# A change to a kernel

A Trainium2 kernel in raw Bass. Each change is traced through the code before it is run; then its result is given, and at the end why.

## The inputs

From the reference program:

~~~python
D_MODEL = 1024
BATCH = 1
SEQ = 256
DEPTH = 1
DEC_BATCH = 8
DEC_SEQ = 1
PAST_LEN = 2048
PAGE_SIZE = 128
POOL_WIDTH = 1024
POOL_WINDOWS = (2, 4, 8, 16)
POOL_GROUPS = len(POOL_WINDOWS)
POOL_GROUP_WIDTH = POOL_WIDTH // POOL_GROUPS
POOL_BUF = max(POOL_WINDOWS) - 1
RET_HEADS = 4
RET_QK_DIM = D_MODEL // RET_HEADS
RET_V_DIM = 2 * D_MODEL // RET_HEADS
RET_QK_WIDTH = RET_HEADS * RET_QK_DIM
RET_V_WIDTH = RET_HEADS * RET_V_DIM
RET_CHUNK = 128
ROPE_BASE = 10000.0
IN_SIZES = (POOL_WIDTH, RET_QK_WIDTH, RET_QK_WIDTH, RET_V_WIDTH, RET_V_WIDTH, D_MODEL, D_MODEL)
IN_WIDTH = sum(IN_SIZES)
IN_SPLITS = tuple(int(s) for s in np.cumsum(IN_SIZES)[:-1])
N_EXPERTS = 32
TOP_K = 4
D_EXPERT = D_MODEL
SWIGLU_LIMIT = 7.0
SWIGLU_ALPHA = 1.702
N_MOD = 6
EPS = 1e-6
kernel_name = "pool_retention_moe_adaln_decode_step"
_drawn_inputs = setup_inputs
def setup_inputs(seed: int = 0) -> dict:
    key = jax.random.key(seed)
    ks = jax.random.split(key, 24)
    f32 = jnp.float32
    D, E, F = D_MODEL, N_EXPERTS, D_EXPERT
    def nrm(k, shape, scale):
        return jax.random.normal(k, shape, f32) * scale
    return {
        "x_prompt": nrm(ks[0], (BATCH, SEQ, D), 1.0),
        "x_sample": nrm(ks[1], (DEC_BATCH, DEC_SEQ, D), 1.0),
        "c_prompt": nrm(ks[2], (BATCH, D), 1.0),
        "c_sample": nrm(ks[3], (DEC_BATCH, D), 1.0),
        "state_pool": nrm(ks[4], (DEPTH, DEC_BATCH, POOL_BUF, POOL_WIDTH), 1.0),
        "state_ret": nrm(ks[5], (DEPTH, DEC_BATCH, RET_HEADS, RET_QK_DIM, RET_V_DIM), 1.0),
        "w_ada": nrm(ks[6], (DEPTH, D, N_MOD * D), 0.5 * D ** -0.5),
        "b_ada": nrm(ks[7], (DEPTH, N_MOD * D), 0.02),
        "norm1_g": 1.0 + nrm(ks[8], (DEPTH, D), 0.1),
        "w_in": nrm(ks[9], (DEPTH, D, IN_WIDTH), D ** -0.5),
        "w_pool": nrm(ks[10], (DEPTH, POOL_GROUPS, POOL_GROUP_WIDTH, POOL_GROUP_WIDTH), POOL_GROUP_WIDTH ** -0.5),
        "pool_scale": 1.0 + nrm(ks[11], (DEPTH, POOL_WIDTH), 0.1),
        "w_up_pool": nrm(ks[12], (DEPTH, POOL_WIDTH, D), POOL_WIDTH ** -0.5),
        "w_up_ret": nrm(ks[13], (DEPTH, RET_V_WIDTH, D), RET_V_WIDTH ** -0.5),
        "w_out": nrm(ks[14], (DEPTH, D, D), D ** -0.5),
        "norm2_g": 1.0 + nrm(ks[15], (DEPTH, D), 0.1),
        "w_router": nrm(ks[16], (DEPTH, D, E), D ** -0.5),
        "b_router": nrm(ks[17], (DEPTH, E), 0.01),
        "w_expert_in": nrm(ks[18], (DEPTH, E, D, 2 * F), D ** -0.5),
        "b_expert_in": nrm(ks[19], (DEPTH, E, 2 * F), 0.01),
        "w_expert_out": nrm(ks[20], (DEPTH, E, F, D), F ** -0.5),
        "b_expert_out": nrm(ks[21], (DEPTH, E, D), 0.01),
        "final_norm_g": 1.0 + nrm(ks[22], (D,), 0.1),
    }
def setup_inputs(seed=0):
    import zlib
    import numpy as np
    out = dict(_drawn_inputs(seed))
    spreads = {}
    factors = {'pool_scale': 2.763, 'b_router': 7.716, 'b_expert_in': 29.991, 'b_expert_out': 36.611}
    for name, (base, spread) in spreads.items():
        noise = np.random.default_rng([zlib.crc32(name.encode()), seed]).standard_normal(out[name].shape)
        drawn = base * np.exp(spread * noise) if base else spread * noise
        out[name] = __import__('jax').numpy.asarray(drawn.astype(out[name].dtype))
    for name, factor in factors.items():
        out[name] = (out[name] * factor).astype(out[name].dtype)
    return out
~~~

## The kernel

This version passes the check below. Parts that the changes do not touch are left out, as marked.

~~~python
from contextlib import ExitStack
import numpy as np
import concourse.bass as bass
from concourse import mybir
F32 = mybir.dt.float32
F32R = mybir.dt.float32r
BF16 = mybir.dt.bfloat16
U32 = mybir.dt.uint32
I32 = mybir.dt.int32
ALU = mybir.AluOpType
ACT = mybir.ActivationFunctionType
AX = mybir.AxisListType.X
P = 128
D = 1024
KC = D // P
TP, TS = 256, 8
T = TP + TS
NB = 1 + TS
COL = 512
HEADS, QK, VD = 4, 256, 512
# ... lines 21 to 24 left out
BUF = 15
E = 32
TOPK = 4
# ... lines 28 to 46 left out
SLOTS = 32
SIDES = P // SLOTS
QUARTER = D // SIDES
OVERS = 8
ITEMS = E + T * TOPK // SLOTS
# ... lines 52 to 57 stand in the diff
CONST = {}
_at = 0
for _name, _w in [("ident", P), ("iota", P), ("selc", T), ("iota3", 3 * E), ("slotval", 3), ("over", 8), ("eye96", 36),
# ... lines 61 to 86 left out
    put("iota", np.tile(np.arange(P), (P, 1)))
# ... lines 88 to 96 left out
    return t
def trunk_kernel(nc, x_prompt, x_sample, c_prompt, c_sample, state_pool, state_ret, w_ada, b_ada, norm1_g, w_in,
# ... lines 99 to 104 stand in the diff
        top = [(nc.sbuf_base + 63) // 64 * 64]
        def at(name, shape, offset, dt=F32):
            return nc.alloc_sbuf_tensor_at(name, shape, dt, offset=offset)
        def size(shape, dt=F32):
            return (int(np.prod(shape[1:])) * (2 if dt == BF16 else 4) + 31) // 32 * 32
        def new(name, shape, dt=F32):
            t = at(name, shape, top[0], dt)
            top[0] += size(shape, dt)
            return t
# ... lines 114 to 126 left out
        ring_at = top[0]
# ... lines 128 to 132 left out
        v_at = top[0]
# ... lines 134 to 169 left out
        top[0] = work
# ... lines 171 to 176 left out
        top[0] = work + (G0 + 16) * T * 4
# ... lines 178 to 181 left out
        onehot = at("onehot", [P, 3, TOPK, E], top[0])
        act = new("act", [2 * SLOTS, COL])
        product = at("product", [P, 3, TOPK, E], top[0])
# ... lines 185 to 190 stand in the diff
        sh_sample = new("sh_sample", [TS, D])
        lin = at("lin", [2 * SLOTS, COL], h_at)
        assert top[0] <= v_at
        rows_at = top[0] = v_at
        rows = new("rows", [P, 3, D])
        assert top[0] <= v_at + 12544
        top[0] = v_at + 12544
# ... lines 198 to 200 left out
        cum_i = new("cum_i", [P, E], I32)
        item_due = new("item_due", [E, ITEMS + 1])
        item_e = new("item_e", [P, ITEMS + 1])
        item_live = new("item_live", [P, ITEMS + 1])
        item_base = new("item_base", [P, ITEMS + 1])
# ... lines 206 to 224 stand in the diff
        sw = new("sw", [NB, E])
        up_a = at("up_a", [P, T], top[0])
        up_b = at("up_b", [P, T], top[0] + size([P, T]))
        picked = new("picked", [P, 3, P])
# ... lines 229 to 234 stand in the diff
        idxf = new("idxf", [P, 3, 8])
        wk = new("wk", [P, 3, TOPK])
# ... lines 237 to 240 left out
        bias_out = new("bias_out", [96, SLOTS], BF16)
# ... lines 242 to 244 left out
        sh_q = new("sh_q", [P, QUARTER])
        assert top[0] <= nc.sbuf_usable_end, (top[0], nc.sbuf_usable_end)
        b_full = at("b_full", [96, 2 * D], v_at + 16384)
# ... lines 248 to 254 stand in the diff
            a, w = CONST[name]
            return ct[0:rows, a:a + w]
        ident = const("ident")
# ... lines 258 to 266 left out
        def sem(name):
            return ctx.enter_context(nc.semaphore(name))
# ... lines 269 to 300 left out
        up_ready, up_taken = sem("up_ready"), sem("up_taken")
        out_ready, x1_ready = sem("out_ready"), sem("x1_ready")
        dve_step = sem("dve_step")
        route_in, bias_in, mask_sum = sem("route_in"), sem("bias_in"), sem("mask_sum")
# ... lines 305 to 311 stand in the diff
        bias_split = sem("bias_split")
        counted, items_summed, dues_ready, dues_summed, xg_taken = sem("counted"), sem("items_summed"), sem("dues_ready"), sem("dues_summed"), sem("xg_taken")
        moe_loaded = [sem(f"moe_loaded{s}") for s in range(CHUNKS)]
        chunk_used = [sem(f"chunk_used{s}") for s in range(CHUNKS)]
        picked_ready, slots_ready, slots_taken = sem("picked_ready"), sem("slots_ready"), sem("slots_taken")
# ... lines 317 to 328 stand in the diff
            order += [("in", n - ADA_FIRST), ("ada", n)]
        shared = len(order)
# ... lines 331 to 336 left out
        def spot(i):
            half = slice(4 * (i % 2), 4 * (i % 2) + 4)
# ... lines 339 to 349 left out
        def _(sp):
            def columns(w, c):
                return w.rearrange("(k p) n -> p k n", p=P)[:, :, c * COL:(c + 1) * COL]
            def fetch(i):
                s = slot_of(i)
                users = [m for m in range(i) if slot_of(m) == s]
                if users:
                    before, m = order[users[-1]]
# ... lines 358 to 361 left out
                kind, n = order[i]
# ... lines 363 to 448 left out
        def _(pe):
# ... lines 450 to 544 left out
            def retained(h, half):
# ... lines 546 to 551 left out
                for c in (2 * half, 2 * half + 1):
# ... lines 553 to 555 left out
                    cols = slice(h * VD + c * P, h * VD + (c + 1) * P)
# ... lines 557 to 682 left out
                    mm = nc.tensor.matmul(ps[0:n, 7, t * E:(t + 1) * E], const("selc", NB)[:, t0:t0 + n], sw[:], start=True, stop=True)
# ... lines 684 to 699 left out
            for j in range(2):
                b0, b1 = ((ring[0], vslot), (ring[2], ring[1]))[j]
                for m in range(4):
# ... lines 703 to 719 left out
                        shifts_routed()
# ... lines 721 to 727 stand in the diff
                pe.wait_ge(xs_sample, k + 1)
# ... lines 729 to 775 left out
            def items_due():
                pe.wait_ge(dues_ready, 1)
# ... lines 778 to 800 stand in the diff
                    if first and t < 2:
# ... lines 802 to 807 left out
                mm.then_inc(xg_ready, 1)
            def pick(q, e):
# ... lines 810 to 813 left out
                mm.then_inc(slots_ready, 1)
# ... lines 815 to 819 left out
            def side(bank, g):
                return ps[SLOTS * g:SLOTS * (g + 1), bank, :]
            def biases(q):
                pe.wait_ge(bias_sel_ready, q + 1)
                pe.wait_ge(hidden_taken, 2 * q + 2)
                for g in range(SIDES):
                    nc.tensor.matmul(side(0, g), bias_sel[:], bsplit[:, g * COL:(g + 1) * COL], start=True, stop=False)
            def hidden(j, e):
                pe.wait_ge(moe_loaded[j], e * 16 + 16)
                w = moe_ring[j][:].rearrange("p k n -> p (k n)").rearrange("p (a n) -> p a n", a=2)
                for a in range(2):
                    for g in range(SIDES):
                        mm = nc.tensor.matmul(side(0, g), xgT[:, a, j * SLOTS:(j + 1) * SLOTS], w[:, a, g * COL:(g + 1) * COL],
                                              start=False, stop=(j == 3 and a == 1))
                mm.then_inc(chunk_used[j], 1)
            def turn_hidden(q):
                pe.wait_ge(act_ready, q + 1)
                pe.sem_inc(paced, 1)
                for a in range(4):
# ... lines 839 to 846 stand in the diff
                    nc.tensor.matmul(side(2, g)[:, 0:QUARTER], bias_out[:], bsplit_out[:, g * QUARTER:(g + 1) * QUARTER], start=True, stop=False)
                pe.wait_ge(act_taken, q + 1)
                for h in range(2):
                    pe.wait_ge(moe_loaded[4 + h], e * 16 + 16)
                    w = moe_ring[4 + h][:].rearrange("p k n -> p (k n)").rearrange("p (a n) -> p a n", a=4)
                    for a in range(4):
                        for g in range(SIDES):
                            mm = nc.tensor.matmul(side(2, g)[:, 0:QUARTER], actT[:, a, h * SLOTS:(h + 1) * SLOTS], w[:, a, g * QUARTER:(g + 1) * QUARTER],
                                                  start=False, stop=(h == 1 and a == 3))
                    mm.then_inc(chunk_used[4 + h], 1)
# ... lines 857 to 860 left out
            pe.wait_ge(xgT_ready, 1)
            hidden(0, 0)
            items_due()
            hidden(1, 0)
# ... lines 865 to 879 stand in the diff
                biases(q)
                pe.wait_ge(xgT_ready, q + 1)
                hidden(0, e)
                turn_hidden(q - 1)
                hidden(1, e)
                outward(q - 1, before)
                gather(q + 1)
# ... lines 887 to 907 stand in the diff
        @block.scalar
        def _(act_e):
# ... lines 910 to 929 left out
            def modulate(h, scale, shift0, count):
                act_e.wait_ge(normed, count)
                for k in range(KC):
                    nc.scalar.activation(h[:, k, 0:TP], h[:, k, 0:TP], ACT.Identity, bias=modT[:, shift0 + k, 0:1],
                                         scale=scale[:, k, 0:1]).then_inc(h_ready, 1)
            act_e.wait_ge(x_copied, KC)
            squares(0)
            for g in range(2):
                act_e.wait_ge(pool_turned, g + 1)
                for k in range(4):
                    mv = nc.scalar.copy(extS[:, 4 * g + k, :, 0:BUF], ps[:, 2 + g, k * 120:(k + 1) * 120].rearrange("p (b t) -> p b t", t=BUF))
                mv.then_inc(pool_copied, 1)
            modulate(hT, scale1, 0, 1)
            def take_keys():
                act_e.wait_ge(late_const, 16)
                for g in range(4):
                    t, hp = g // 2, g % 2
                    act_e.wait_ge(k_turned, g + 1)
                    for h in (2 * hp, 2 * hp + 1):
                        nc.scalar.activation(kdec[:, t, h * QK:(h + 1) * QK], ps[:, V_TURNED[g], (h % 2) * QK:(h % 2 + 1) * QK], ACT.Copy,
                                             scale=const("kdecay")[:, t * HEADS + h:t * HEADS + h + 1]).then_inc(k_copied, 1)
# ... lines 951 to 961 left out
            def make_outer(n):
# ... lines 963 to 966 left out
                for c in range(2):
                    nc.scalar.activation(outer[:, n % 2, c, :], ps[:, 4 + n % 2, :], ACT.Copy,
                                         scale=projT[:, K0 + 2 * h + c, TP + b:TP + b + 1]).then_inc(outer_ready, 1)
# ... lines 970 to 1022 left out
            for k in range(KC):
# ... lines 1024 to 1026 left out
                nc.scalar.activation(xs[:, k, 0:TP], xT[:, k, 0:TP], ACT.Copy, scale=scale2[:, k, 0:1]).then_inc(xs_ready, 1)
# ... lines 1028 to 1031 left out
            for t in range(2):
                for h in range(2):
                    nc.scalar.activation(rows[:, t, h * COL:(h + 1) * COL], ps[:, 2 * t + h, :], ACT.Copy, scale=rstd3[:, t:t + 1]).then_inc(rows_ready, 1)
            act_e.wait_ge(exp_in, 1)
            nc.scalar.activation(wk[:], wk[:], ACT.Exp).then_inc(exp_out, 1)
            act_e.sem_inc(eo_taken, 1)
# ... lines 1038 to 1049 stand in the diff
                act_e.wait_ge(act_turned, q + 1)
# ... lines 1051 to 1071 stand in the diff
                nc.scalar.activation(small[:, 5 + t:6 + t], small[:, 5 + t:6 + t], ACT.Sqrt).then_inc(std_ready, 1)
            act_e.wait_ge(std_ready, 3)
# ... lines 1074 to 1081 left out
        def _(dve):
            done = [0]
            def step(ins):
                done[0] += 1
                ins.then_inc(dve_step, 1)
                dve.wait_ge(dve_step, done[0])
            tt, ts, stt, cp = nc.vector.tensor_tensor, nc.vector.tensor_scalar, nc.vector.scalar_tensor_tensor, nc.vector.tensor_copy
            step(nc.vector.memset(cT[:], 0.0))
            dve.wait_ge(c_turned, 1)
            cp(cT[:, :, 0:NB], ps[:, 7, 0:KC * NB].rearrange("p (k n) -> p k n", n=NB)).then_inc(c_copied, 1)
            dve.wait_ge(vec_turned, 1)
            cp(vecT[:], ps[:, 6, 0:72]).then_inc(vec_copied, 1)
            def norm(h, base):
                dve.wait_ge(sq_summed, base + KC)
                ts(rstd[:], ps[:, 6, 0:T], 1.0 / D, EPS, ALU.mult, ALU.add).then_inc(var_ready, 1)
# ... lines 1097 to 1099 left out
            def modulate_samples(h, scale, shift0):
                step(tt(h[:, :, TP:T], h[:, :, TP:T], scale[:, :, 1:NB], ALU.mult))
                tt(h[:, :, TP:T], h[:, :, TP:T], modT[:, shift0:shift0 + KC, 1:NB], ALU.add).then_inc(samples_ready, 1)
# ... lines 1103 to 1204 left out
            def split_low(i):
                rest, cols = vtok[0:TS, 2, i * D:(i + 1) * D], slice(i * D, (i + 1) * D)
# ... lines 1207 to 1241 left out
            cp(projT[:, V0:V0 + 16, TP:T], ps[:, 6, 0:16 * TS].rearrange("p (c t) -> p c t", t=TS)).then_inc(so_copied, 1)
            for h in range(HEADS):
                dve.wait_ge(o_squared, h + 1)
                step(tt(o_sq[h % 2][:, 0:2, :], o_sq[h % 2][:, 0:2, :], o_sq[h % 2][:, 2:4, :], ALU.add))
                tt(o_sq[h % 2][:, 0, :], o_sq[h % 2][:, 0, :], o_sq[h % 2][:, 1, :], ALU.add).then_inc(o_added, 1)
            dve.wait_ge(o_summed, HEADS)
            ts(o_rs[:], ps[:, 4:8, 0:T], 1.0 / VD, EPS, ALU.mult, ALU.add).then_inc(var_ready, 1)
            def take_pool_branch(first, end):
                for n in range(first, end):
                    dve.wait_ge(up_ready, n + 1)
                    dve.wait_ge(gate_taken, 4 * (IN_BLOCKS - PLAIN))
                    tt(projT[:, U0 + n, :], ps[:, n % 4, 0:T], projT[:, GA0 + n, :], ALU.mult).then_inc(up_taken, 1)
# ... lines 1254 to 1267 left out
            dve.sem_inc(o_normed, 1)
            take_pool_branch(4, KC)
            dve.wait_ge(up_taken, KC)
            for n in range(KC):
# ... lines 1272 to 1274 left out
                dve.sem_inc(up_taken, 1)
                if n == 1:
                    dve.wait_ge(shift_routed, 1)
                    tt(sw[:], ps[0:NB, 4, 0:E], rbias[0:NB], ALU.add).then_inc(sw_ready, 1)
# ... lines 1279 to 1285 stand in the diff
                    dve.wait_ge(spread_rows, 1)
                    step(cp(rb[:, 0:2, :], ps[:, 7, 0:2 * E].rearrange("p (t e) -> p t e", t=2)))
                    step(cp(rb[0:TS, 2, :], ps[0:TS, 7, 2 * E:3 * E]))
                    dve.sem_inc(rb_taken, 1)
            dve.wait_ge(bias_split, 1)
            for n in range(KC):
# ... lines 1292 to 1296 left out
                tt(xT[:, n, TP:T], xT[:, n, TP:T], up_a[:, 0:TS], ALU.add).then_inc(x1_ready, 1)
                dve.wait_ge(x1_ready, n + 1)
                tt(xs[:, n, TP:T], xT[:, n, TP:T], scale2[:, n, 1:NB], ALU.mult).then_inc(xs_sample, 1)
            dve.wait_ge(xs_used, KC)
            cp(lt[:, 0:T], ps[0:2 * E, 6, 0:T]).then_inc(lt_ready, 1)
            dve.wait_ge(lt_turned, 1)
            turned = ps[:, 5, 0:6 * E].rearrange("p (t e) -> p t e", t=3)
            ts(rstd3[:], turned[:, :, E], 1.0 / D, EPS, ALU.mult, ALU.add).then_inc(var_ready, 1)
            dve.wait_ge(std_ready, 3)
            step(nc.vector.reciprocal(rstd3[:], rstd3[:]))
            dve.sem_inc(rstd3_ready, 1)
# ... lines 1308 to 1312 left out
            dve.sem_inc(exp_in, 1)
# ... lines 1314 to 1321 left out
            dve.sem_inc(mask_sum, 1)
# ... lines 1323 to 1325 left out
            dve.sem_inc(hidden_taken, 2)
            for t in range(3):
                ts(picked[:, t, :], const("slot"), rankm[:, t, 0:1], None, ALU.is_equal).then_inc(picked_ready, 1)
            for h in range(2):
                cols = slice(h * COL, (h + 1) * COL)
                stt(rows[0:TS, 2, cols], ps[0:TS, (7, 4)[h], :], rstd3[0:TS, 2:3], sh_sample[:, cols], ALU.mult, ALU.add).then_inc(last_rows_ready, 1)
# ... lines 1332 to 1335 left out
            dve.sem_inc(items_summed, 1)
            dve.wait_ge(xg_ready, 1)
            tt(xg[:], ps[:, 1, 0:QUARTER], sh_q[:], ALU.add).then_inc(xg_taken, 1)
# ... lines 1339 to 1352 stand in the diff
            step(tt(wk[:], wk[:], each(wsum[:], TOPK), ALU.mult))
            step(tt(product[:], onehot[:], wk[:].unsqueeze(3).broadcast_to(shape), ALU.mult))
            step(nc.vector.tensor_reduce(slot_v[:, :, :, 1], product[:].rearrange("p t k e -> p t e k"), AX, ALU.add))
# ... lines 1356 to 1359 left out
            step(tt(item_e[:], ps[:, 1, DUES:DUES + ITEMS + 1], item_live[:], ALU.mult))
            step(cp(item_i[:], item_e[:]))
# ... lines 1362 to 1400 stand in the diff
                ts(glu_l[:], lin[:], LIMIT, -LIMIT, ALU.min, ALU.max).then_inc(glu_step, 1)
                dve.wait_ge(glu_ready, q + 1)
                dve.sem_inc(hidden_taken, 1)
                dve.wait_ge(glu_step, 2 * q + 1)
                stt(glu_l[:], glu_l[:], 1.0, glu_g[:], ALU.add, ALU.mult).then_inc(glu_step, 1)
# ... lines 1406 to 1416 stand in the diff
            def finish_rows(t):
                n = TILES[t][1]
# ... lines 1419 to 1428 stand in the diff
            finish_rows(1)
# ... lines 1430 to 1432 left out
        def _(pool):
            done = [0]
            def step(ins):
                done[0] += 1
                ins.then_inc(pool_step, 1)
                pool.wait_ge(pool_step, done[0])
            tt, ts, cp = nc.gpsimd.tensor_tensor, nc.gpsimd.tensor_scalar, nc.gpsimd.tensor_copy
            pool.wait_ge(h_ready, KC)
            pool.dma_start(ct[:, EARLY_W:CONST_W], consts[:, EARLY_W:CONST_W]).then_inc(late_const, 16)
            for g in range(8):
                pool.dma_start(b_rows[g // 4][GROUP * (g % 4):GROUP * (g % 4 + 1)],
                               b_ada[:, 2 * D + g * COL:2 * D + (g + 1) * COL].broadcast_to([GROUP, COL])).then_inc(rows_biased, 16)
# ... lines 1445 to 1460 left out
            pool.sem_inc(pool_done, 1)
# ... lines 1462 to 1466 left out
            for g in range(4):
                kind, half = g // 2, g % 2
                pool.dma_start(kept_rows[kind, :, half * COL:(half + 1) * COL], mod_stage[1 + kind][GROUP * (2 + half):GROUP * (2 + half) + NB]).then_inc(rows_kept, 16)
# ... lines 1470 to 1472 left out
            cp(sel_split[:], const("sel", 96)).then_inc(split_prepared, 1)
# ... lines 1474 to 1482 left out
            pool.dma_start(sh_first[:], kept_rows[0, 0:1].broadcast_to([TS, D])).then_inc(rows_back, 16)
            for g in range(SIDES):
# ... lines 1485 to 1490 stand in the diff
            for i in range(3):
                pool.dma_start(b_full_out[32 * i:32 * i + 32], b_expert_out[0]).then_inc(bias_in, 16)
            pool.dma_start(routew[:], w_router[0].rearrange("(k p) e -> p k e", p=P)).then_inc(route_in, 16)
            pool.dma_start(rbias[:], b_router.broadcast_to([P, E])).then_inc(route_in, 16)
            pool.wait_ge(bias_in, 96)
            for full, dst in ((b_full[:, 0:D], bsplit[:, 0:D]), (b_full[:, D:2 * D], bsplit[:, D:2 * D]), (b_full_out[:], bsplit_out[:])):
# ... lines 1497 to 1500 left out
                step(cp(high, b_part[:]))
                step(cp(dst[32:64], high[32:64]))
# ... lines 1503 to 1534 stand in the diff
_OUTS = [(1, TP, D), (TS, 1, D), (1, 1, BUF, D), (1, 1, HEADS, QK, VD), (1, TS, BUF, D), (1, TS, HEADS, QK, VD)]
# ... lines 1536 to 1551 left out
~~~

## The check

Each version is built for the chip and then run in the instruction-level simulator with its race detector on. The run must end, and the outputs must be finite and agree with the reference within bounds. A version can fail by a data race, a semaphore race, a deadlock, NaN or inf, wrong values, a read of memory that it has not written, or a refusal by the build. The simulator fills memory that was never written with NaN and refuses most reads of bytes that still belong to an earlier tile.

## Change 1, to the kernel above

~~~diff
--- before.py
+++ after.py
@@ -52,6 +52,8 @@
 SLOT_STEPS = 2
 DUES, BASES = 264, 384
 ACC = 4
+FED_SLOTS, FED_ROWS, FED_OUT, FED_SAMPLES, FED_LAST, FED_ALL = 1, 3, 4, 5, 7, 8
+SUM_NEXT, SUM_LAST, SUM_SAMPLES, SUM_ALL = 2, 3, 4, 5
 CHUNKS = 6
 GAMMA = [float(np.exp(np.log(np.float32(1) - np.float32(2) ** np.float32(-5 - h)))) for h in range(HEADS)]
 TILES = [(0, P), (P, P), (TP, TS)]
@@ -99,6 +101,7 @@
                  w_pool, pool_scale, w_up_pool, w_up_ret, w_out, norm2_g, w_router, b_router, w_expert_in,
                  b_expert_in, w_expert_out, b_expert_out, final_norm_g, consts,
                  y_prompt, y_sample, new_pool_prompt, new_ret_prompt, new_pool_sample, new_ret_sample):
+    moe_rows = nc.dram_tensor("moe_rows", (T, D), F32, kind="Internal").ap()
     kept_rows = nc.dram_tensor("kept_rows", (2, NB, D), F32, kind="Internal").ap()
     ctx = ExitStack()
     with ctx:
@@ -185,6 +188,7 @@
         glu_g = new("glu_g", [2 * SLOTS, COL])
         glu_l = new("glu_l", [2 * SLOTS, COL])
         glu_s = new("glu_s", [2 * SLOTS, COL])
+        ostage = new("ostage", [SLOTS, D])
         assert top[0] <= h_at
         top[0] = h_at
         sh_first = new("sh_first", [TS, D])
@@ -206,19 +210,19 @@
         item_i = new("item_i", [P, ITEMS + 1], I32)
         assert top[0] <= v_at + 14848
         top[0] = v_at + 14848
+        gate_side = new("gate_side", [P, QUARTER])
+        gate_sample = new("gate_sample", [SIDES * TS, QUARTER])
         out_rows = new("out_rows", [P, QUARTER])
         gated = new("gated", [P, QUARTER])
         slot_rows = new("slot_rows", [P, TP])
         slot_samples = new("slot_samples", [P, SIDES * TS])
         sample_sum = new("sample_sum", [SIDES * TS, QUARTER])
-        slots_f = new("slots_f", [P, ITEMS + 2])
+        slot_f = new("slot_f", [P, 1])
+        last_i = new("last_i", [P, 1], I32)
         zero_h = new("zero_h", [SLOTS, COL], BF16)
-        slots_w = new("slots_w", [P, ITEMS + 1])
         assert top[0] <= v_at + 27136
         top[0] = v_at + 27136
-        gate_side = new("gate_side", [P, QUARTER])
-        gate_sample = new("gate_sample", [SIDES * TS, QUARTER])
-        top[0] = v_at + 27136 + size([NB, D])
+        gate_rows = new("gate_rows", [NB, D])
         g_final = new("g_final", [P, D])
         lt = new("lt", [2 * E, 3 * P])
         rb = new("rb", [P, 3, E])
@@ -229,6 +233,9 @@
         bias_sel = new("bias_sel", [96, SLOTS], BF16)
         slot_v = new("slot_v", [P, 3, E, 2])
         rankm = new("rankm", [P, 3, E])
+        slot_u = new("slot_u", [P, 1], U32)
+        slots_u = new("slots_u", [P, ITEMS + 1], U32)
+        slots_w = new("slots_w", [P, ITEMS + 1])
         logits = new("logits", [P, 3, E])
         top8 = new("top8", [P, 3, 8])
         idx8 = new("idx8", [P, 3, 8], U32)
@@ -248,7 +255,8 @@
         b_full_out = at("b_full_out", [96, D], work + (G0 + 16) * T * 4)
         b_part = at("b_part", [96, D], work + G0 * T * 4)
         b_half = at("b_half", [96, D], work + G0 * T * 4 + size([96, D]), BF16)
-        y_out = [at(f"y_out{t}", [P, D], rows_at + 4096 * t) for t in range(3)]
+        y_out = [at(f"y_out{t}", [P, D], ring_at + 4096 * t) for t in range(3)]
+        y_in = [at(f"y_in{t}", [P, D], rows_at + 4096 * t) for t in range(2)]
         y_sq = [at(f"y_sq{t}", [P, D], ring_at + 12288 + 4096 * t) for t in range(3)]
         ps = ctx.enter_context(nc.psum_tensor("ps", [P, 8, 512], F32))
         def const(name, rows=P):
@@ -305,7 +313,7 @@
         routes_ready, exp_in, exp_out, ranked = sem("routes_ready"), sem("exp_in"), sem("exp_out"), sem("ranked")
         rows_biased, rows_kept, rows_back, shift_routed, sw_ready = sem("rows_biased"), sem("rows_kept"), sem("rows_back"), sem("shift_routed"), sem("sw_ready")
         spread_rows, rb_taken, late_in = sem("spread_rows"), sem("rb_taken"), sem("late_in")
-        out_bias_ready = sem("out_bias_ready")
+        moe_cleared, out_bias_ready = sem("moe_cleared"), sem("out_bias_ready")
         xs_ready, xs_sample, xs_used = sem("xs_ready"), sem("xs_sample"), sem("xs_used")
         lt_ready, lt_turned, rstd3_ready = sem("lt_ready"), sem("lt_turned"), sem("rstd3_ready")
         rows_ready = sem("rows_ready")
@@ -317,12 +325,12 @@
         bias_sel_ready, xg_ready, xg_turned, xgT_ready = sem("bias_sel_ready"), sem("xg_ready"), sem("xg_turned"), sem("xgT_ready")
         hidden_taken, glu_ready, sig_ready, glu_step, act_ready = sem("hidden_taken"), sem("glu_ready"), sem("sig_ready"), sem("glu_step"), sem("act_ready")
         act_turned, act_taken = sem("act_turned"), sem("act_taken")
-        eo_taken, out_gated, slots_spread = sem("eo_taken"), sem("out_gated"), sem("slots_spread")
-        gates_in, samples_summed, samples_added = sem("gates_in"), sem("samples_summed"), sem("samples_added")
+        eo_taken, eo_stored, rows_free, slot_u_ready = sem("eo_taken"), sem("eo_stored"), sem("rows_free"), sem("slot_u_ready")
         paced = sem("paced")
         lin_ready = sem("lin_ready")
         last_rows_ready = sem("last_rows_ready")
-        combined, sample_gated = sem("combined"), sem("sample_gated")
+        rows_in, gates_in, gates_spread = sem("rows_in"), sem("gates_in"), sem("gates_spread")
+        sum_fed, combined = sem("sum_fed"), sem("combined")
         y_squared, y_ready, y_stored = sem("y_squared"), sem("y_ready"), sem("y_stored")
         order = [("ada", n) for n in range(ADA_FIRST)]
         for n in range(ADA_FIRST, ADA_CHUNKS):
@@ -721,7 +729,7 @@
                     elif n == 2:
                         shifts_spread()
             pe.wait_ge(up_taken, 2 * KC)
-            pe.wait_ge(rows_back, 16 * 6)
+            pe.wait_ge(rows_back, 16 * 7)
             pe.wait_ge(rb_taken, 1)
             def scaled_turned(k):
                 pe.wait_ge(xs_ready, k + 1)
@@ -778,23 +786,22 @@
                 nc.tensor.matmul(ps[:, 1, DUES:DUES + ITEMS + 1], ones[0:E], item_due[:], start=True, stop=True)
                 nc.tensor.matmul(ps[:, 1, BASES:BASES + ITEMS + 1], item_nb[:], item_due[:], start=True, stop=True).then_inc(dues_summed, 1)
             def sums_begun():
+                pe.wait_ge(sum_fed, FED_ROWS)
                 for g in range(SIDES):
                     nc.tensor.matmul(ps[:, ACC + g, :], zero_h[:, 0:P], zero_h[:], start=True, stop=False)
                     for t in range(2):
+                        half = slice(t * QUARTER, (t + 1) * QUARTER)
                         for k in range(2):
                             nc.tensor.matmul(ps[:, ACC + g, t * QUARTER + k * P:t * QUARTER + (k + 1) * P], xT[:, 2 * g + k, t * P:(t + 1) * P], ident, start=False, stop=False)
-                nc.tensor.matmul(ps[0:SIDES * TS, 2, QUARTER:2 * QUARTER], slot_samples[:], out_rows[:], start=True, stop=True).then_inc(samples_summed, 1)
-            def combine(q, last=False):
-                pe.wait_ge(slots_spread, q + 2)
-                pe.wait_ge(out_gated, q + 2)
-                pe.sem_inc(paced, 1)
+                        nc.tensor.matmul(ps[:, ACC + g, half], ident, y_in[t][:, g * QUARTER:(g + 1) * QUARTER], start=False, stop=False)
+            def combine(last):
+                pe.wait_ge(sum_fed, FED_LAST if last else FED_OUT)
                 for t in range(2):
                     for g in range(SIDES):
                         slots = slice(SLOTS * g, SLOTS * (g + 1))
                         mm = nc.tensor.matmul(ps[:, ACC + g, t * QUARTER:(t + 1) * QUARTER], slot_rows[slots, t * P:(t + 1) * P], gated[slots], start=False, stop=last and t == 1)
-                if last:
-                    mm.then_inc(combined, 1)
-                nc.tensor.matmul(ps[0:SIDES * TS, 2, QUARTER:2 * QUARTER], slot_samples[:], out_rows[:], start=True, stop=True).then_inc(samples_summed, 1)
+                mm.then_inc(combined, 1)
+                nc.tensor.matmul(ps[0:SIDES * TS, 2, QUARTER:2 * QUARTER], slot_samples[:], out_rows[:], start=True, stop=True).then_inc(combined, 1)
             def gather(q, first=False):
                 pe.wait_ge(picked_ready, 3 * q + 3)
                 for t, (t0, n) in enumerate(TILES):
@@ -839,8 +846,6 @@
                     mm = turn(ps[:, 3, 2 * P + 2 * SLOTS * a:2 * P + 2 * SLOTS * (a + 1)], act[:].rearrange("s (p a) -> s a p", a=4)[:, a, :])
                 mm.then_inc(act_turned, 1)
             def outward(q, e):
-                pe.wait_ge(samples_added, q + 2)
-                pe.sem_inc(paced, 1)
                 pe.wait_ge(out_bias_ready, q + 1)
                 pe.wait_ge(eo_taken, q + 1)
                 for g in range(SIDES):
@@ -865,15 +870,14 @@
             pe.wait_ge(routes_ready, 1)
             pick(0, None)
             hidden(2, 0)
-            items = pe.value_load(cum_i[0:1, E - 1:E], min_val=E, max_val=ITEMS)
+            final = pe.value_load(last_i[0:1, 0:1], min_val=E - 1, max_val=ITEMS - 1)
             second = pe.value_load(item_i[0:1, 1:2], min_val=0, max_val=E - 1)
             pe.wait_ge(slots_taken, SLOT_STEPS)
             pick(1, second)
             gather(1)
             hidden(3, 0)
             turn_gathered(1)
-            sums_begun()
-            with pe.Fori(1, items) as q:
+            with pe.Fori(1, final) as q:
                 before = pe.value_load(item_i[0:1, bass.ds(q - 1, 1)], min_val=0, max_val=E - 1)
                 e = pe.value_load(item_i[0:1, bass.ds(q, 1)], min_val=0, max_val=E - 1)
                 after = pe.value_load(item_i[0:1, bass.ds(q + 1, 1)], min_val=0, max_val=E - 1)
@@ -887,21 +891,34 @@
                 hidden(2, e)
                 hidden(3, e)
                 turn_gathered(q + 1)
-                combine(q - 1)
                 pe.wait_ge(slots_taken, SLOT_STEPS * q + SLOT_STEPS)
                 pick(q + 1, after)
-            last = pe.value_load(item_i[0:1, bass.ds(items - 1, 1)], min_val=0, max_val=E - 1)
-            pe.wait_ge(slots_taken, SLOT_STEPS * items + SLOT_STEPS)
-            pe.wait_ge(hidden_taken, 2 * items + 2)
+            last = pe.value_load(item_i[0:1, bass.ds(final, 1)], min_val=0, max_val=E - 1)
+            before = pe.value_load(item_i[0:1, bass.ds(final - 1, 1)], min_val=0, max_val=E - 1)
+            for h in range(2):
+                mm = nc.tensor.matmul(ps[:, ACC + h, :], const("selc", NB)[:, 0:P], gate_rows[:, h * COL:(h + 1) * COL], start=True, stop=True)
+            mm.then_inc(gates_spread, 1)
+            biases(final)
+            pe.wait_ge(xgT_ready, final + 1)
+            hidden(0, last)
+            turn_hidden(final - 1)
+            hidden(1, last)
+            outward(final - 1, before)
+            hidden(2, last)
+            hidden(3, last)
+            sums_begun()
+            combine(False)
+            turn_hidden(final)
+            pe.wait_ge(hidden_taken, 2 * final + 4)
             pe.sem_inc(paced, 1)
             for h in range(2):
                 nc.tensor.matmul(ps[0:TS, h, :], zero_h[:, 0:TS], zero_h[:], start=True, stop=False)
             for k in range(KC):
                 nc.tensor.matmul(ps[0:TS, k // 4, (k % 4) * P:(k % 4 + 1) * P], xT[:, k, TP:T], ident, start=False, stop=False)
-            turn_hidden(items - 1)
-            outward(items - 1, last)
-            combine(items - 1, True)
-            pe.wait_ge(sample_gated, 1)
+            pe.wait_ge(sum_fed, FED_SAMPLES)
+            outward(final, last)
+            combine(True)
+            pe.wait_ge(sum_fed, FED_ALL)
             for g in range(SIDES):
                 mm = nc.tensor.matmul(ps[0:TS, g // 2, (g % 2) * QUARTER:(g % 2 + 1) * QUARTER], ident[0:SIDES * TS, TS * g:TS * (g + 1)], sample_sum[:], start=False, stop=(g % 2 == 1))
             mm.then_inc(combined, 1)
@@ -1038,12 +1055,13 @@
             def take_gathered(q):
                 act_e.wait_ge(xg_turned, q + 1)
                 nc.scalar.copy(xgT[:].rearrange("p a s -> p (a s)"), ps[:, 3, 0:2 * P]).then_inc(xgT_ready, 1)
-            def squash(q):
+            def squash(q, last=False):
                 act_e.wait_ge(chunk_used[3], q + 1)
                 nc.scalar.copy(lin[:], ps[2 * SLOTS:P, 0, :]).then_inc(lin_ready, 1)
                 act_e.wait_ge(lin_ready, q + 1)
                 act_e.sem_inc(hidden_taken, 1)
-                take_gathered(q + 1)
+                if not last:
+                    take_gathered(q + 1)
                 act_e.wait_ge(glu_ready, q + 1)
                 nc.scalar.activation(glu_s[:], glu_g[:], ACT.Sigmoid, scale=ALPHA).then_inc(sig_ready, 1)
             def take_hidden(q):
@@ -1051,21 +1069,33 @@
                 nc.scalar.copy(actT[:].rearrange("p a s -> p (a s)"), ps[:, 3, 2 * P:2 * P + 8 * SLOTS]).then_inc(act_taken, 1)
             def take_outward(q):
                 act_e.wait_ge(chunk_used[5], q + 1)
+                act_e.wait_ge(rows_free, q + 1)
+                act_e.wait_ge(slots_taken, SLOT_STEPS * q + SLOT_STEPS)
+                for g in range(SIDES):
+                    side = slice(SLOTS * g, SLOTS * (g + 1))
+                    mv = nc.scalar.activation(ostage[:, g * QUARTER:(g + 1) * QUARTER], ps[side, 2, 0:QUARTER], ACT.Copy, scale=slots_w[side, bass.ds(q, 1)])
+                mv.then_inc(eo_taken, 1)
+            take_gathered(0)
+            def take_scaled(q):
+                act_e.wait_ge(chunk_used[5], q + 1)
                 act_e.wait_ge(slots_taken, SLOT_STEPS * q + SLOT_STEPS)
                 nc.scalar.activation(out_rows[:], ps[:, 2, 0:QUARTER], ACT.Copy, scale=slots_w[:, bass.ds(q, 1)]).then_inc(eo_taken, 1)
-            take_gathered(0)
+            act_e.wait_ge(moe_cleared, 32)
             act_e.wait_ge(routes_ready, 1)
-            items = act_e.value_load(cum_i[0:1, E - 1:E], min_val=E, max_val=ITEMS)
+            final = act_e.value_load(last_i[0:1, 0:1], min_val=E - 1, max_val=ITEMS - 1)
             squash(0)
-            with act_e.Fori(1, items) as q:
+            with act_e.Fori(1, final) as q:
                 take_hidden(q - 1)
                 take_outward(q - 1)
                 squash(q)
-            take_hidden(items - 1)
-            take_outward(items - 1)
+            take_hidden(final - 1)
+            take_scaled(final - 1)
+            squash(final, True)
+            take_hidden(final)
+            take_scaled(final)
             def square_rows(t):
                 n = TILES[t][1]
-                act_e.wait_ge(combined, (1, 1, 2)[t])
+                act_e.wait_ge(combined, SUM_LAST if t < 2 else SUM_ALL)
                 nc.scalar.activation(cut_rows(y_sq[t][0:n], t), summed(t), ACT.Square, accum_out=small[0:n, 2 + t:3 + t]).then_inc(y_squared, 1)
             def take_root(t):
                 act_e.wait_ge(var_ready, 4 + t)
@@ -1279,7 +1309,7 @@
                 elif n == 2:
                     step(cp(upper_h[:], const("upper")))
                     step(cp(ones_h[:], ones))
-                    dve.wait_ge(rows_back, 16 * 6)
+                    dve.wait_ge(rows_back, 16 * 7)
                     step(tt(sh_sample[:], sh_sample[:], sh_first[:], ALU.subtract))
                     step(nc.vector.memset(rb[:], 0.0))
                     step(nc.vector.memset(lt[:], 0.0))
@@ -1339,14 +1369,8 @@
             dve.wait_ge(counted, 2)
             step(ts(item_due[:], const("iota", E)[:, 0:ITEMS + 1], ps[0:E, 6, 1 + E:2 + E], None, ALU.is_ge))
             step(cp(cum_i[:], ps[:, 6, 1:1 + E]))
+            step(ts(last_i[:], ps[:, 6, E:1 + E], -1.0, None, ALU.add))
             dve.sem_inc(dues_ready, 1)
-            step(nc.vector.memset(slot_samples[:], 0.0))
-            step(nc.vector.memset(slots_f[:, 0:1], -1.0))
-            step(nc.vector.memset(out_rows[:], 0.0))
-            step(nc.vector.memset(sample_sum[:], 0.0))
-            step(nc.vector.memset(zero_h[:], 0.0))
-            dve.sem_inc(samples_added, 1)
-            dve.wait_ge(gates_in, 16 * 2 * SIDES)
             dve.wait_ge(exp_out, 1)
             step(nc.vector.tensor_reduce(wsum[:], wk[:], AX, ALU.add))
             step(nc.vector.reciprocal(wsum[:], wsum[:]))
@@ -1362,39 +1386,18 @@
             step(tt(item_base[:], order, ps[:, 1, BASES:BASES + ITEMS + 1], ALU.subtract))
             step(stt(item_base[:], item_base[:], float(SLOTS), item_live[:], ALU.mult, ALU.mult))
             dve.sem_inc(routes_ready, 1)
-            items = dve.value_load(cum_i[0:1, E - 1:E], min_val=E, max_val=ITEMS)
+            final = dve.value_load(last_i[0:1, 0:1], min_val=E - 1, max_val=ITEMS - 1)
             def choose(q, e):
                 for t in range(3):
                     ts(picked[:, t, :], const("slot"), item_base[:, bass.ds(q, 1)], rankm[:, t, bass.ds(e, 1)], ALU.add, ALU.is_equal).then_inc(picked_ready, 1)
-            def take_slots(q, at_q, at_f):
+            def take_slots(q, at_q):
                 dve.wait_ge(slots_ready, q + 1)
-                ts(slots_f[:, at_f], ps[:, 1, QUARTER:QUARTER + 1], const("skip"), None, ALU.add).then_inc(slots_taken, 1)
+                ts(slots_u[:, at_q], ps[:, 1, QUARTER:QUARTER + 1], const("skip"), None, ALU.add).then_inc(slots_taken, 1)
                 cp(slots_w[:, at_q], ps[:, 1, QUARTER + 1:QUARTER + 2]).then_inc(slots_taken, 1)
-            def spread_slots(q):
-                dve.wait_ge(slots_taken, SLOT_STEPS * q + SLOT_STEPS)
-                for g in range(SIDES):
-                    side = slice(SLOTS * g, SLOTS * (g + 1))
-                    ts(slot_samples[side, TS * g:TS * (g + 1)], const("iota")[side, 0:TS], float(TP), slots_f[side, bass.ds(q, 1)], ALU.add, ALU.is_equal)
-                ts(slot_rows[:, 0:P], const("iota"), slots_f[:, bass.ds(q, 1)], None, ALU.is_equal)
-                ts(slot_rows[:, P:TP], const("iota"), float(P), slots_f[:, bass.ds(q, 1)], ALU.add, ALU.is_equal).then_inc(slots_spread, 1)
-            def add_samples(q):
-                dve.wait_ge(samples_summed, q + 1)
-                dve.wait_ge(samples_added, q + 1)
-                tt(sample_sum[:], sample_sum[:], ps[0:SIDES * TS, 2, QUARTER:2 * QUARTER], ALU.add).then_inc(samples_added, 1)
-            def gate_outward(q):
-                dve.wait_ge(eo_taken, q + 1)
-                tt(gated[:], out_rows[:], gate_side[:], ALU.mult).then_inc(out_gated, 1)
             def take_gathered(q):
                 dve.wait_ge(xg_ready, q + 1)
                 tt(xg[:], ps[:, 1, 0:QUARTER], sh_q[:], ALU.add).then_inc(xg_taken, 1)
-            take_slots(0, slice(0, 1), slice(1, 2))
-            with dve.Fori(0, items) as q:
-                after = dve.value_load(item_i[0:1, bass.ds(q + 1, 1)], min_val=0, max_val=E - 1)
-                dve.wait_ge(slots_ready, q + 1)
-                choose(q + 1, after)
-                spread_slots(q)
-                take_gathered(q + 1)
-                gate_outward(q)
+            def make_act(q):
                 dve.wait_ge(chunk_used[3], q + 1)
                 ts(glu_g[:], ps[0:2 * SLOTS, 0, :], LIMIT, None, ALU.min).then_inc(glu_ready, 1)
                 dve.wait_ge(lin_ready, q + 1)
@@ -1406,11 +1409,41 @@
                 dve.wait_ge(glu_step, 2 * q + 2)
                 dve.wait_ge(sig_ready, q + 1)
                 tt(act[:], glu_l[:], glu_s[:], ALU.mult).then_inc(act_ready, 1)
-                take_slots(q + 1, bass.ds(q + 1, 1), bass.ds(q + 2, 1))
-                add_samples(q)
-            spread_slots(items)
+            take_slots(0, slice(0, 1))
+            with dve.Fori(0, final) as q:
+                after = dve.value_load(item_i[0:1, bass.ds(q + 1, 1)], min_val=0, max_val=E - 1)
+                dve.wait_ge(slots_ready, q + 1)
+                choose(q + 1, after)
+                take_gathered(q + 1)
+                make_act(q)
+                take_slots(q + 1, bass.ds(q + 1, 1))
+            def spread_slots(q):
+                step(cp(slot_f[:], slots_u[:, bass.ds(q, 1)]))
+                for g in range(SIDES):
+                    side = slice(SLOTS * g, SLOTS * (g + 1))
+                    ts(slot_samples[side, TS * g:TS * (g + 1)], const("iota")[side, 0:TS], float(TP), slot_f[side], ALU.add, ALU.is_equal)
+                ts(slot_rows[:, 0:P], const("iota"), slot_f[:], None, ALU.is_equal)
+                ts(slot_rows[:, P:TP], const("iota"), float(P), slot_f[:], ALU.add, ALU.is_equal).then_inc(sum_fed, 1)
+            def gate_outward(q):
+                dve.wait_ge(eo_taken, q + 2)
+                tt(gated[:], out_rows[:], gate_side[:], ALU.mult).then_inc(sum_fed, 1)
+            step(nc.vector.memset(slot_samples[:], 0.0))
+            step(nc.vector.memset(zero_h[:], 0.0))
             step(nc.vector.memset(small[:, 2:5], 0.0))
-            gate_outward(items)
+            spread_slots(final - 1)
+            dve.wait_ge(gates_in, 16 * 2 * SIDES)
+            dve.wait_ge(gates_spread, 1)
+            dve.wait_ge(rows_in, 16 * (2 + SIDES))
+            for t in range(2):
+                tt(y_in[t][:], y_in[t][:], ps[:, ACC:ACC + 2, :].rearrange("p b n -> p (b n)"), ALU.mult).then_inc(sum_fed, 1)
+            gate_outward(final - 1)
+            make_act(final)
+            dve.wait_ge(combined, SUM_NEXT)
+            step(tt(sample_sum[:], sample_sum[:], ps[0:SIDES * TS, 2, QUARTER:2 * QUARTER], ALU.add))
+            dve.sem_inc(sum_fed, 1)
+            spread_slots(final)
+            dve.wait_ge(late_in, 16)
+            gate_outward(final)
             def variance(t):
                 dve.wait_ge(y_squared, t + 1)
                 ts(small[:, 5 + t:6 + t], small[:, 2 + t:3 + t], 1.0 / D, EPS, ALU.mult, ALU.add).then_inc(var_ready, 1)
@@ -1419,10 +1452,9 @@
                 dve.wait_ge(std_ready, 5 + t)
                 step(nc.vector.reciprocal(small[:, 5 + t:6 + t], small[:, 5 + t:6 + t]))
                 stt(cut_rows(y_out[t][0:n], t), summed(t), small[0:n, 5 + t:6 + t], cut_rows(g_final[0:n], t), ALU.mult, ALU.mult).then_inc(y_ready, 1)
-            dve.wait_ge(late_in, 16)
-            add_samples(items)
-            dve.wait_ge(samples_added, items + 2)
-            tt(sample_sum[:], sample_sum[:], gate_sample[:], ALU.mult).then_inc(sample_gated, 1)
+            dve.wait_ge(combined, SUM_SAMPLES)
+            step(tt(sample_sum[:], sample_sum[:], ps[0:SIDES * TS, 2, QUARTER:2 * QUARTER], ALU.add))
+            tt(sample_sum[:], sample_sum[:], gate_sample[:], ALU.mult).then_inc(sum_fed, 1)
             variance(0)
             variance(1)
             finish_rows(0)
@@ -1485,6 +1517,7 @@
                 pool.dma_start(sh_q[SLOTS * g:SLOTS * (g + 1)], kept_rows[0, 0:1, g * QUARTER:(g + 1) * QUARTER].broadcast_to([SLOTS, QUARTER])).then_inc(rows_back, 16)
             pool.dma_start(sh_sample[:], kept_rows[0, 1:NB]).then_inc(rows_back, 16)
             pool.wait_ge(o_normed, 1)
+            pool.dma_start(gate_rows[:], kept_rows[1]).then_inc(rows_back, 16)
             for i in range(3):
                 pool.dma_start(b_full[32 * i:32 * i + 32], b_expert_in[0]).then_inc(bias_in, 16)
             pool.wait_ge(up_taken, KC)
@@ -1503,32 +1536,58 @@
                 step(tt(full, b_part[:], high, ALU.subtract))
                 step(cp(dst[64:96], full[64:96]))
             pool.sem_inc(bias_split, 1)
+            step(nc.gpsimd.memset(b_full[:, 0:11 * P], 0.0))
+            for i in range(2):
+                pool.dma_start(moe_rows.rearrange("t n -> (t n)").rearrange("(p i n) -> p i n", p=96, i=2)[:, i, :], b_full[:, 0:11 * P]).then_inc(moe_cleared, 16)
+            pool.wait_ge(moe_cleared, 32)
+            pool.sem_inc(rows_free, 1)
             for g in range(SIDES):
-                pool.dma_start(gate_side[SLOTS * g:SLOTS * (g + 1)], kept_rows[1, 0:1, g * QUARTER:(g + 1) * QUARTER].broadcast_to([SLOTS, QUARTER])).then_inc(gates_in, 16)
-                pool.dma_start(gate_sample[TS * g:TS * (g + 1)], kept_rows[1, 1:NB, g * QUARTER:(g + 1) * QUARTER]).then_inc(gates_in, 16)
+                cols = slice(g * QUARTER, (g + 1) * QUARTER)
+                pool.dma_start(gate_side[SLOTS * g:SLOTS * (g + 1)], kept_rows[1, 0:1, cols].broadcast_to([SLOTS, QUARTER])).then_inc(gates_in, 16)
+                pool.dma_start(gate_sample[TS * g:TS * (g + 1)], kept_rows[1, 1:NB, cols]).then_inc(gates_in, 16)
             pool.wait_ge(mask_sum, 1)
             first = const("eye96", 96)[:, 0:1].broadcast_to([96, SLOTS])
             cp(bias_sel[:], first).then_inc(bias_sel_ready, 1)
             cp(bias_out[:], first).then_inc(out_bias_ready, 1)
             pool.wait_ge(routes_ready, 1)
             pool.dma_start(g_final[:], final_norm_g.unsqueeze(0).broadcast_to([P, D])).then_inc(late_in, 16)
-            items = pool.value_load(cum_i[0:1, E - 1:E], min_val=E, max_val=ITEMS)
+            final = pool.value_load(last_i[0:1, 0:1], min_val=E - 1, max_val=ITEMS - 1)
             def bias_column(dst, e, ready):
                 column = const("eye96", 96)[:, bass.ds(e, 1)]
                 cp(dst[:], column.broadcast_to([96, SLOTS])).then_inc(ready, 1)
+            def scatter(q, here):
+                pool.wait_ge(eo_taken, q + 2)
+                pool.sem_inc(paced, 1)
+                cp(slot_u[:], slots_u[:, bass.ds(q, 1)]).then_inc(slot_u_ready, 1)
+                bias_column(bias_out, here, out_bias_ready)
+                pool.wait_ge(slot_u_ready, q + 1)
+                pool.sem_inc(paced, 1)
+                pool.indirect_dma_start(out=moe_rows, out_offset=bass.IndirectOffsetOnAxis(ap=slot_u[0:SLOTS, 0:1], axis=0),
+                                        in_=ostage[:], in_offset=None,
+                                        bounds_check=T - 1, oob_is_err=False, compute_op=ALU.add).then_inc(eo_stored, 16)
+                pool.wait_ge(eo_stored, q * 16 + 16)
+                pool.sem_inc(rows_free, 1)
             second = pool.value_load(item_i[0:1, 1:2], min_val=0, max_val=E - 1)
             pool.wait_ge(chunk_used[0], 1)
             pool.sem_inc(paced, 1)
             bias_column(bias_sel, second, bias_sel_ready)
-            with pool.Fori(1, items) as q:
+            with pool.Fori(1, final) as q:
                 here = pool.value_load(item_i[0:1, bass.ds(q, 1)], min_val=0, max_val=E - 1)
                 after = pool.value_load(item_i[0:1, bass.ds(q + 1, 1)], min_val=0, max_val=E - 1)
                 pool.wait_ge(chunk_used[0], q + 1)
                 pool.sem_inc(paced, 1)
                 bias_column(bias_sel, after, bias_sel_ready)
-                pool.wait_ge(eo_taken, q + 1)
-                pool.sem_inc(paced, 1)
-                bias_column(bias_out, here, out_bias_ready)
+                scatter(q - 1, here)
+            last = pool.value_load(item_i[0:1, bass.ds(final, 1)], min_val=0, max_val=E - 1)
+            pool.wait_ge(xg_ready, final + 1)
+            pool.sem_inc(paced, 1)
+            for t in range(2):
+                pool.dma_start(y_in[t][:], moe_rows[t * P:(t + 1) * P]).then_inc(rows_in, 16)
+            for g in range(SIDES):
+                pool.dma_start(sample_sum[TS * g:TS * (g + 1)], moe_rows[TP:T, g * QUARTER:(g + 1) * QUARTER]).then_inc(rows_in, 16)
+            pool.wait_ge(eo_taken, final + 1)
+            pool.sem_inc(paced, 1)
+            bias_column(bias_out, last, out_bias_ready)
 _INS = ["x_prompt", "x_sample", "c_prompt", "c_sample", "state_pool", "state_ret", "w_ada", "b_ada", "norm1_g", "w_in",
         "w_pool", "pool_scale", "w_up_pool", "w_up_ret", "w_out", "norm2_g", "w_router", "b_router", "w_expert_in",
         "b_expert_in", "w_expert_out", "b_expert_out", "final_norm_g"]
~~~

### Trace

1. Hunks in order.
- Constants FED_* and SUM_* are added.
- DRAM `moe_rows` is added.
- SBUF `ostage` is new below `h_at`. `gate_side`, `gate_sample`, `slot_f` and `last_i` go in the block from v_at+14848. `gate_rows` is at v_at+27136. `slot_u`, `slots_u` and `slots_w` are near the top.
- `y_out` moves to the ring, and `y_in` is laid over `rows`.
- Semaphores are swapped: `moe_cleared`, `eo_stored`, `rows_free`, `slot_u_ready`, `rows_in`, `gates_spread` and `sum_fed` come in.
- PE: `rows_back` goes to 16*7, `sums_begun` and `combine` are rewritten, the loop ends at `final`, and a tail handles `final-1` and `final`.
- ACT: `take_outward` fills `ostage`, and `take_scaled` fills `out_rows` for the last two items.
- DVE: `last_i` is new, the loop is shorter and the tail is long.
- Pool: `gate_rows` load, clear of `moe_rows`, scatter-add, and reload.

2. Is `sum_fed` counted right? `spread_slots(final - 1)` gives 1, the two `y_in` products give 2 and 3 (FED_ROWS), and `gate_outward(final - 1)` gives 4 (FED_OUT). The sample add gives 5 (FED_SAMPLES), `spread_slots(final)` 6, `gate_outward(final)` 7 (FED_LAST), and the gated sample sum 8 (FED_ALL). All come from DVE, in one order. The values agree.

3. `combined`: `combine(False)` adds two, giving SUM_NEXT=2. `combine(True)` gives 3 (SUM_LAST) and 4 (SUM_SAMPLES), and the last sample matmuls give 5 (SUM_ALL). PE is the only source.

4. `eo_taken` starts at 1. Trips q=1..final-1 take items 0..final-2, so the count is `final`. `take_scaled(final-1)` makes it final+1, which is what `gate_outward(final - 1)` waits for (q+2). The final one makes it final+2. Could `take_scaled(final)` overwrite `out_rows` while the gate or sample matmul still reads it? It needs `chunk_used[5]` at final+1, and `outward(final)` follows `wait_ge(sum_fed, FED_SAMPLES)`. That in turn follows DVE's wait for SUM_NEXT, the sample matmul's own increment. Ordered.

5. Biases. `bias_sel_ready` is 1, then 2 (`second`), then one per trip, so final+1, which `biases(final)` wants. `out_bias_ready` is 1, plus final-1 scatters, so `final`. `outward(final-1)` wants `final`, and the column is item final-1. The closing `bias_column(bias_out, last, ...)` gives final+1 after `eo_taken` final+1, so outward(final-1) has finished reading.

6. Can the tail hang? After its loop PE issues the gate-row matmuls with only `gate_rows` as a new input, and waits for nothing from DVE's tail until `sums_begun`. DVE waits for `gates_spread` and `rows_in`. Pool sends `rows_in` after `xg_ready` final+1, from `gather(final)` in PE's last trip. DVE's `gate_outward(final-1)` needs ACT `take_scaled(final-1)`, which needs `outward(final-1)`, placed before `sums_begun` on PE. `make_act(final)` needs `hidden(3, last)`, also before. `turn_hidden(final)` then needs `act_ready` final+1, which DVE reaches without needing more of PE than that. No cycle.

7. Gathered items: `squash(final-1)` takes xg of `final`, and `squash(final, True)` skips the next. PE's last `turn_gathered` is also `final`. Matched. `hidden_taken` is 2+2(final+1) = 2*final+4, the awaited number.

8. PE dropped its wait on `slots_taken` before clearing bank 1. `take_slots(final)` reads bank 1 on DVE before the tail's steps and before DVE's `hidden_taken` increment. ScalarE and VectorE queues are strict FIFO per the Trainium skill's PSUM page, and the tail's `step` waits show later completions. PE waits for 2*final+4, which includes that increment.

9. Same-engine read after write: `slots_u[q]` is written by `ts` with `slots_taken`, and DVE no longer waits for `slots_taken`. Three `step(memset)` calls with semaphore waits stand between the loop and `cp(slot_f...)`, so the data has landed. `slot_f` itself is stepped. The second spread rewrites `slot_rows` only after SUM_NEXT, when combine(False) has read it.

10. PSUM: the gate matmuls write banks 4 and 5 with start=True, and DVE reads both before sum_fed 3. `sums_begun` waits for 3 and reopens banks 4 to 7. Bank 2's second half is written by `combine(False)` after FED_OUT, so ACT has read the first half. DVE's read precedes FED_SAMPLES, and so `outward(final)`. No bank is touched by two engines at once.

11. Scatter. `rows_free` starts at 1 after the clear. ACT waits for q+1 before writing `ostage`, and Pool adds one after `eo_stored` reaches 16(q+1). The DMA page warns that accumulates must be serialized and that indices within one must be unique. The wait serializes them, and one item's slots hold different tokens of one expert. Empty slots rely on `const("skip")` lying past T-1; its value is in left-out lines, and the U32 cast needs it nonnegative. A Pool-issued accumulate is the legal engine. The clear covers 96*2*1408 = 270336 = 264*1024 elements, exactly. Items final-1 and final never go through DRAM, and the reload follows the wait for the last store.

12. `y_in` overlies `rows` tiles 0 and 1, last read by `gather(final)`. Pool's `xg_ready` final+1 closes it. `y_out` in the ring is written after SUM_LAST, when all expert matmuls are complete.

13. New block offsets: gate_side 14848, gate_sample 15872, out_rows 16896, gated 17920, slot_rows 18944, slot_samples 19968, sample_sum 20096, slot_f 21120, last_i 21152, zero_h 21184, end 22208, under 27136. `b_full` spans 16384 to 24576, and the clear uses 16384 to 22016. Pool's gate loads follow `wait_ge(moe_cleared, 32)`. But `last_i` at 21152 is written by DVE before `dues_ready`. Is that after the clear DMA has read those bytes? DVE has waited for `bias_split`, which is too early. The link would be `bias_sel_ready` 1, sent by Pool after the clear, through PE `biases(0)` and then `counted`. PE's call of `biases(0)` and the `counted` increments are in left-out lines, so the order stays open on the page. In time, the clear is far ahead of routing. If the link is absent, this is a race.

14. Space: `slot_u` 32 and `slots_u`, `slots_w` 288 each add 608 bytes near the top, and `ostage` adds 4096 before `h_at`. Neither total can be formed. `gate_rows` fills exactly the `size([NB, D])` hole already reserved. Its load makes seven `rows_back` DMAs, matching 16*7 in both waits.

15. ACT reads PSUM partitions at 32g and writes `ostage` from 0, with the scale pointer on the same 32g rows. The starts are quadrant aligned. `min_val=E - 1` fits items >= E, so the loops run at least 30 trips.

16. Weighing: all counts close, and no hang or wrong slot was found. The riskiest new access is the early `last_i` write over `b_full`, whose closing line is not printed. The riskiest one that closes is the scatter-add, by `pool.wait_ge(eo_stored, q * 16 + 16)`. The forecast is a pass, with a data race as the main alternative.

Verdict before the run: it passes the check (chance of passing: 73 in 100).

### Result

The version failed with a data race.

~~~text
RaceCondition: Single-core race (core 0)
WRITE(gate_side_128) without proper synchronization with prior op READ(vslot_85) which is PE instruction #1097, but this WRITE is only synchronized with PE instructions through #1065. The current op is SDMA packets on SWDGE queue 0 (qPoolDynamic) engines 0,1,2,3,4,5,6,7,8,9,10,11,12,13,14,15 (#57 on engine 0).
Prior Instruction I-2368 :  PE Matmult out=[dt.float32@ps_set+512:[[4096, 128], [1, 264]]] in=[dt.float32@projT_62_set+10296:[[19008, 128], [1, 264]], dt.float32@vslot_85_set+3712:[[4096, 128], [1, 128]]] start_tensor_calc=False stop_tensor_calc=True tile_size=(128, 128) tile_position=(0, 0)  update:S[up_ready]++1
Current Instruction I-4704 :  PL DMACopy out=[dt.float32@gate_side_128_set:[[256, 32], [1, 256]]] in=[dt.float32@kept_rows_set+9216:[[0, 32], [1, 256]]] queue=qPoolDynamic mode=Copy oob_is_err=True cce_op=AluOpType.bypass single_packet=False ant_dge_precooked=False  update:S[gates_in]+=16
~~~

## Trying a fix

Pool's DMA into `gate_side` (WRITE) is unordered after PE #1097, a matmul reading `vslot` from float 3712; Pool is ordered only through PE #1065. The change moved `gate_side` from v_at+27136 to v_at+14848, and 14848/4 = 3712, so `vslot` likely starts at v_at. `gate_sample`, at 15872, then overlaps its last 512 bytes. Pool's `up_taken` wait for KC covers only the pool branch; the `b0, b1` matmuls follow. The loads need a point behind every `vslot` reader. `mask_sum` is sent after DVE's `lt_turned` wait, so it also covers a possible later `vslot` tenant, which `up_taken` at 2 * KC might not. Moving that existing wait suffices. `last_i`, at 21152, lies likewise in the `b_full` bytes that the clear DMAs read: DVE should wait for `moe_cleared`.

~~~diff
--- before.py
+++ after.py
@@ -1370,4 +1370,5 @@
             step(ts(item_due[:], const("iota", E)[:, 0:ITEMS + 1], ps[0:E, 6, 1 + E:2 + E], None, ALU.is_ge))
             step(cp(cum_i[:], ps[:, 6, 1:1 + E]))
+            dve.wait_ge(moe_cleared, 32)
             step(ts(last_i[:], ps[:, 6, E:1 + E], -1.0, None, ALU.add))
             dve.sem_inc(dues_ready, 1)
@@ -1542,9 +1543,9 @@
             pool.wait_ge(moe_cleared, 32)
             pool.sem_inc(rows_free, 1)
+            pool.wait_ge(mask_sum, 1)
             for g in range(SIDES):
                 cols = slice(g * QUARTER, (g + 1) * QUARTER)
                 pool.dma_start(gate_side[SLOTS * g:SLOTS * (g + 1)], kept_rows[1, 0:1, cols].broadcast_to([SLOTS, QUARTER])).then_inc(gates_in, 16)
                 pool.dma_start(gate_sample[TS * g:TS * (g + 1)], kept_rows[1, 1:NB, cols]).then_inc(gates_in, 16)
-            pool.wait_ge(mask_sum, 1)
             first = const("eye96", 96)[:, 0:1].broadcast_to([96, SLOTS])
             cp(bias_sel[:], first).then_inc(bias_sel_ready, 1)
~~~

With `mask_sum` awaited first, all eight gate loads follow the PE work that DVE awaited through `lt_turned`, so the `vslot` reads are behind them. DVE needs `gates_in` only in its tail, and `moe_cleared` depends on nothing DVE does after `bias_split`, so neither wait closes a cycle. No count or address changes. The remaining risk is a fault further on, in the scatter or the tail, which the early stop kept from running; a pass is likelier. Chance of passing: 77 in 100.

The patched version failed with a data race.

~~~text
PsumBankConflict: PSUM bank conflict (core 0): PE WRITE(ps) and the earlier PE WRITE(ps) both use PSUM bank 5, partitions 0-31, and nothing orders them: the earlier instruction is PE instruction #5853 and engine PE is only synchronized with PE instructions through #5829. PSUM collision: two Tensor Engine matmuls from different row tiles (stationary operands at SBUF partitions 0 and 32, tiling mode 32x128) write the same PSUM bank quadrant (partitions 0-127 and 0-127) without ordering. The PE array runs different row tiles of one tiling mode concurrently; on trn2 this is NRT error 1004 (PSUM_COLLISION) at 4 or more fp32 columns per matmul and silently wrong sums at 1-2 columns. Order the two with a semaphore wait, or put them on different banks. (neuron-cc's scheduler fences such pairs, in a pass concourse does not run; Tile serializes the accesses to each PSUM bank.)
[cut]
~~~

### A second try, on top of the first

The first fault is gone: the run got past the gate loads to a fault in PE's tail that it had hidden. Two matmuls of row tiles 0 and 32 write bank 5 unordered; the earlier is PE #5853, and PE is synchronized through #5829. The message is cut, so the later is identified by count. If #5829 ends `outward(final - 1)`, `hidden(2, last)` and `hidden(3, last)` take 16, `sums_begun` starts at #5846 with seven per side, and #5853 is the `zero_h` matmul for g = 1, K = 32 at partition 0. `combine(False)` follows with `slot_rows[slots]` at partition 32. Moving `sums_begun` directly before it set this off; banks 6 and 7 share it. PE must wait for its own `sums_begun`. Reusing `gates_spread` is safe: its second increment follows DVE's wait through `sum_fed`.

~~~diff
--- before.py
+++ after.py
@@ -794,5 +794,7 @@
                         for k in range(2):
                             nc.tensor.matmul(ps[:, ACC + g, t * QUARTER + k * P:t * QUARTER + (k + 1) * P], xT[:, 2 * g + k, t * P:(t + 1) * P], ident, start=False, stop=False)
-                        nc.tensor.matmul(ps[:, ACC + g, half], ident, y_in[t][:, g * QUARTER:(g + 1) * QUARTER], start=False, stop=False)
+                        mm = nc.tensor.matmul(ps[:, ACC + g, half], ident, y_in[t][:, g * QUARTER:(g + 1) * QUARTER], start=False, stop=False)
+                mm.then_inc(gates_spread, 1)
+                pe.wait_ge(gates_spread, 2)
             def combine(last):
                 pe.wait_ge(sum_fed, FED_LAST if last else FED_OUT)
~~~

The last `y_in` matmul completes after every `zero_h` matmul, so PE's wait at 2 orders all four banks before either `combine`, whose two calls use the same row tile per bank. PE waits only for work it has already issued, so no cycle arises. DVE's wait at 1 is unaffected. The remaining risk is a later fault in the sample sums or the final normalization, not yet run; few accesses are left, so a pass is likelier. Chance of passing: 80 in 100.

The patched version passed the check.

The pass bears out both repairs, though not on a chip. The gate loads and `combine` are now ordered after the accesses they raced with. The gate loads now start later, and PE lets `sums_begun` finish before `combine`. "PE must wait" is too strong: the message also offers different banks. The count gives the earlier matmul, #5853, and not the later one, as the second try says; the later one follows from the row tile at partition 32, since its own line is cut. The `vslot` start, a later tenant, and #5829 were guesses at left-out lines; no run tested the `last_i` wait alone.

## Why change 1 failed

Before the change the gates lay at `v_at + 27136`, likely past the slot, and `combine` followed `sums_begun` through `chunk_used[5]`, `eo_taken` and `out_gated`. The messages give the rules: a write follows the earlier read, and different row tiles of one tiling mode that write the same PSUM bank quadrant need an order. By the Trainium skill's overview and PSUM pages, a chip could take gate values as weights and raise a collision; whether timing hides the first, or the matmuls over all 128 rows that stand between the two row tiles in `sums_begun` keep those apart, is not run.

The trace in hindsight. Step 13 went wrong. It computed "gate_side 14848" and then compared the block only with `b_full`, from 16384. "Pool's gate loads follow `wait_ge(moe_cleared, 32)`" closed the overlap with the clear, and was silently taken to cover the bytes below 16384.

No step asked what lived there earlier. The printed hints were `b_full` placed exactly at `v_at + 16384`, the operand `vslot` in the up pass, and Pool's last compute wait being only `up_taken` at KC, while PE itself later waits for `2 * KC`.

Step 10 tested the banks for two engines only: "No bank is touched by two engines at once". It did not test PE against itself, although it named the reopening of banks 4 to 7 just before `combine(False)`.

Step 13's other suspicion, `last_i` at 21152 inside the cleared 16384 to 22016, was never reported. The patched version orders that write with `dve.wait_ge(moe_cleared, 32)`, so whether the order was there already stays open.

To carry over. When a change moves a buffer into space that other tensors used earlier, find the last reads and writes of those bytes and check that the waits before the buffer's first write, by a DMA or an engine, reach them. When it moves matmuls together, compare their row tiles in each bank as well, even on one engine.
